# A change to a kernel

A Trainium2 kernel in raw Bass. Each change is traced through the code before it is run; then its result is given, and at the end why.

## The inputs

From the reference program:

~~~python
D_MODEL = 1024
BATCH = 1
SEQ = 512
DEPTH = 2
CHUNK = 64
HEAD_DIM = 64
ROPE_THETA = 10000.0
EPS = 1e-6
NEG = -1e30
SWA_WINDOW = 128
SWA_CHUNKS = SWA_WINDOW // CHUNK
SWA_Q_HEADS = 8
SWA_KV_HEADS = 2
SWA_GROUP = SWA_Q_HEADS // SWA_KV_HEADS
SWA_WIDTH = SWA_Q_HEADS * HEAD_DIM
SWA_KV_WIDTH = SWA_KV_HEADS * HEAD_DIM
SSM_WIDTH = 256
SSM_GROUP_CH = 16
SSM_GROUPS = SSM_WIDTH // SSM_GROUP_CH
SSM_STATE = 64
SSM_DT_MIN = 1e-3
SSM_DT_MAX = 1e-1
FOX_HEADS = 4
FOX_WIDTH = FOX_HEADS * HEAD_DIM
FOX_BLOCK = 128
MIX_WIDTH = SWA_WIDTH + SSM_WIDTH + FOX_WIDTH
D_FF = 2816
IN_SIZES = (SWA_WIDTH, SWA_KV_WIDTH, SWA_KV_WIDTH, SSM_WIDTH, FOX_WIDTH, FOX_WIDTH, FOX_WIDTH, FOX_HEADS)
IN_WIDTH = sum(IN_SIZES)
IN_SPLITS = tuple(int(s) for s in np.cumsum(IN_SIZES)[:-1])
MIX_SPLITS = (SWA_WIDTH, SWA_WIDTH + SSM_WIDTH)
kernel_name = "hymba_swa_s5_fox_macaron_trunk"
~~~

The reference program's inputs, by name, type and shape:

~~~text
x: float32 [1, 512, 1024]
norm_gains: float32 [2, 6, 1024]
ffn1_gate: float32 [2, 1024, 2816]
ffn1_up: float32 [2, 1024, 2816]
ffn1_down: float32 [2, 2816, 1024]
w_in: float32 [2, 1024, 1796]
swa_sinks: float32 [2, 8]
ssm_lambda_re: float32 [2, 16, 64]
ssm_lambda_im: float32 [2, 16, 64]
ssm_log_dt: float32 [2, 16]
ssm_b_re: float32 [2, 16, 64, 16]
ssm_b_im: float32 [2, 16, 64, 16]
ssm_c_re: float32 [2, 16, 16, 64]
ssm_c_im: float32 [2, 16, 16, 64]
ssm_d: float32 [2, 256]
ssm_glu_w: float32 [2, 256, 256]
ssm_glu_b: float32 [2, 256]
fox_f_bias: float32 [2, 4]
mix_norm_gain: float32 [2, 1024]
w_out: float32 [2, 1024, 1024]
ffn2_gate: float32 [2, 1024, 2816]
ffn2_up: float32 [2, 1024, 2816]
ffn2_down: float32 [2, 2816, 1024]
~~~

## The kernel

This version passes the check below. Parts that the changes do not touch are left out, as marked.

~~~python
from contextlib import ExitStack
import numpy as np
import concourse.bass as bass
from concourse import mybir
F32 = mybir.dt.float32
F32R = mybir.dt.float32r
BF16 = mybir.dt.bfloat16
I32 = mybir.dt.int32
ALU = mybir.AluOpType
ACT = mybir.ActivationFunctionType
AX = mybir.AxisListType
P = 128
SEQ = 512
D_MODEL = 1024
DEPTH = 2
N_MLOAD = 2
D_FF = 2816
KD = D_MODEL // P
KF = D_FF // P
KH = KF // 2
TOK = SEQ // P
HD = 64
# ... lines 23 to 27 left out
EPS = 1e-6
NEG = -1e30
SCALE = HD ** -0.5
LAG_N, LAG_T, LAG_PV = 2, 3, 4
PROBS = 3
# ... lines 33 to 39 left out
SET_J = 8
# ... lines 41 to 50 left out
RAW_SLOTS, SPLIT_SLOTS = 4, 2
N_GU, N_DOWN, N_IN, N_OUT = 2 * KF, 2 * KD, 16, KD
# ... lines 53 to 55 left out
U_OUT = U_IN + N_IN
U_GU2 = U_OUT + N_OUT
U_DOWN2 = U_GU2 + N_GU
U_LAYER = U_DOWN2 + N_DOWN
STAGE_UNIT = (U_GU1, U_IN, U_GU2)
STAGE_X = (0, 1, 3)
STAGE_GAIN = (0, 2, 4)
X_SIG, X_QA, X_ROT, X_QF = 2, 3, 4, 5
# ... lines 64 to 74 left out
ITEM_CHUNKS = 4
# ... lines 76 to 83 left out
def bank_of(m):
    if m in IN_BANK0:
        return 0, IN_BANK0.index(m)
    if m in IN_BANK1:
        return 1, IN_BANK1.index(m)
    return {2: 2, 3: 3, 4: 5, 5: 6, TILE["kc0"]: 7, TILE["qc1"]: 6}[m], None
def gu_slot(u, s=1):
    if u >= 4:
        return u % 2
# ... lines 93 to 98 stand in the diff
    return (1, 0, X_ROT, X_QA)[i] if i < 4 else (i + 1) % 2
def out_bank(d):
    return (6, 1, 2, 3, 4, 5, 2, 5)[d]
def gu_pair(f):
    return f if f < 4 else f % 2
def ahead(s, i):
    pi = s % 3
    half = pi == 1 and i in (2, 3)
# ... lines 107 to 109 left out
def n_first(s):
    return 5 if s % 3 == 1 else 4
# ... lines 112 to 138 left out
def build(nc, x, norm_gains, ffn1_gate, ffn1_up, ffn1_down, w_in, swa_sinks, lam_re, lam_im, log_dt,
# ... lines 140 to 146 left out
    with ExitStack() as ctx:
        def sb(name, shape, dt=F32):
            return ctx.enter_context(nc.sbuf_tensor(name, shape, dt))
        def sem(name):
            return ctx.enter_context(nc.semaphore(name))
        hT = sb("hT", [P, KD, SEQ])
        with ExitStack() as alias:
            hrow = alias.enter_context(nc.sbuf_tensor("hrow", [P, KD, SEQ], F32))
        xl = sb("xl", [P, KD, SEQ], F32R)
        with ExitStack() as alias:
            yF = alias.enter_context(nc.sbuf_tensor("yF", [P, KD, SEQ], F32))
        xh = sb("xh", [P, KD, SEQ], F32R)
        raw = sb("raw", [P, RAW_SLOTS, KH, P])
# ... lines 160 to 166 left out
        sq = sb("sq", [P, 2, SEQ])
        acc = sb("acc", [P, SEQ])
        rstd = sb("rstd", [P, SEQ])
        prm = sb("prm", [P, R_A])
        ident = sb("ident", [P, P])
        identb = sb("identb", [P, P], BF16)
        maskb = sb("maskb", [P, K_COS - K_CAUSAL], BF16)
        ones = sb("ones", [P, P])
# ... lines 175 to 185 left out
        stat = sb("stat", [P, PROBS, 3 * ITEM_CHUNKS])
        rrow = sb("rrow", [P, TOK])
        sb("pad", [P, PAD])
        with ExitStack() as inside:
            Hh = inside.enter_context(nc.sbuf_tensor("Hh", [P, KF, SEQ], F32R))
            Hl = inside.enter_context(nc.sbuf_tensor("Hl", [P, KF, SEQ], F32R))
        with ExitStack() as alias:
            alias.enter_context(nc.sbuf_tensor("par_head", [P, 8, SEQ], F32))
            par = alias.enter_context(nc.sbuf_tensor("par", [P, 2, SEQ], F32))
            maskf = alias.enter_context(nc.sbuf_tensor("maskf", [P, K_COS - K_CAUSAL], F32))
            alias.enter_context(nc.sbuf_tensor("par_rest", [P, 12 * SEQ - (K_COS - K_CAUSAL)], F32))
            xrow = alias.enter_context(nc.sbuf_tensor("xrow", [P, KD, SEQ], F32))
        with ExitStack() as setup:
            def at(name, shape):
                return setup.enter_context(nc.sbuf_tensor(name, shape, F32))
# ... lines 201 to 257 left out
        ps = [ctx.enter_context(nc.psum_tensor(f"ps{b}", [P, SEQ], F32)) for b in range(8)]
# ... lines 259 to 262 left out
        SET_BANK = (4, 5)
        BU_BANK, POST_BANK, PRE_BANK = (6, 7), 6, 7
        DOWN = (4, 5)
# ... lines 266 to 272 stand in the diff
        w_split = sem("weight_split_ready")
        unit_done = sem("unit_multiplied")
        gu_free = sem("gate_up_banks_free")
# ... lines 276 to 279 left out
        h_lo = sem("ffn_inside_split_ready")
        sq_rdy = sem("square_of_output_ready")
        yv = sem("gained_output_ready")
# ... lines 283 to 293 left out
        y_used = sem("output_bank_used")
        post_sum = sem("post_norm_sum_ready")
        post_r = sem("post_norm_rstd_ready")
        h_new = sem("residual_tile_ready")
# ... lines 298 to 304 left out
        ln_rdy = sem("norm_logarithm_ready")
# ... lines 306 to 371 left out
        gl_v = sem("glu_step_by_vector")
        gl_a = sem("glu_step_by_scalar")
        gl_lg = sem("glu_logits_ready")
# ... lines 375 to 383 stand in the diff
        def view2(t):
            return t.rearrange("p a b -> p (a b)")
        def w_high(slot, k0, k1):
            return wh[:, slot, k0:k1, :] if slot < SPLIT_SLOTS else (whx, whq, whr, whf)[slot - SPLIT_SLOTS][:, k0:k1, :]
        def w_low(slot, k0, k1):
            return wl[:, slot, k0:k1, :] if slot < SPLIT_SLOTS else (wlx, wlq, wlr, wlf)[slot - SPLIT_SLOTS][:, k0:k1, :]
        def w_tile(high, slot, k):
            return (w_high if high else w_low)(slot, k, k + 1).rearrange("p a n -> p (a n)")
        @block.sync
        def _(sp):
# ... lines 394 to 398 left out
            sp.dma_start(par[0:96, 0, 0:P], norm_gains.rearrange("l g (k p) -> (l g k) p", p=P)).then_inc(s_in, 16)
            sp.dma_start(ident[:, :], const[:, K_ID:K_ID + P]).then_inc(s_in, 16)
            def late_params():
                sp.dma_start(par[R_LRE:R_LRE + 16, 1, 0:P],
                             lam_re.rearrange("l (t g) s -> (l t) (g s)", g=2)).then_inc(s_par, 16)
                sp.dma_start(par[R_LIM:R_LIM + 16, 1, 0:P],
                             lam_im.rearrange("l (t g) s -> (l t) (g s)", g=2)).then_inc(s_par, 16)
                sp.dma_start(par[R_LDT:R_LDT + 16, 1, P:P + 2],
                             log_dt.rearrange("l (t g) -> (l t) g", g=2)).then_inc(s_par, 16)
                sp.dma_start(par[R_B:R_B + 16, 1, 0:P], mix_gain.rearrange("l (k p) -> (l k) p", p=P)).then_inc(s_par, 16)
                sp.dma_start(par[R_B + 16:R_C, 1, 0:P], glu_b.rearrange("l (k p) -> (l k) p", p=P)).then_inc(s_par, 16)
                sp.dma_start(maskf[:, :], const[:, K_CAUSAL:K_COS]).then_inc(s_par, 16)
            def load(n, slot, dst, src):
                sp.wait_ge(w_split, n + 1)
                sp.sem_inc(sp_gate, 1)
# ... lines 414 to 419 stand in the diff
                    for i in range(4):
                        if i == 2:
                            x_half(1)
                        if i:
                            load(i, i, raw[:, i, 0:KD, :], columns((gate, up)[i % 2], l, slice(i // 2 * P, i // 2 * P + P)))
                    late_params()
                with sp.Fori(1 if first else 0, KF // 2) as j:
# ... lines 427 to 432 stand in the diff
                        load(l * U_LAYER + j * 4 + base_down + i, i, raw[:, i, :, :],
                             down[bass.ds(l, 1), rows, bass.ds(j * (2 * P) + (i // 2) * P, P)]
                             .rearrange("a (k p) f -> p (a k) f", p=P))
            def mixer_params(l):
                sp.wait_ge(y_used, l * (3 * KD) + KD + 2)
                sp.dma_start(view2(cosr[:, :, :]), const[:, K_COS:K_ALL]).then_inc(m_load, 16)
                sp.dma_start(gluw[:, :, :], glu_w[bass.ds(l, 1)].rearrange("a (k p) n -> p (a k) n", p=P)).then_inc(m_load, 16)
            for l in range(DEPTH):
                ffn_loads(l, U_GU1, U_DOWN1, ffn1_gate, ffn1_up, ffn1_down)
                for m, (_, c0) in enumerate(COLS):
# ... lines 443 to 446 left out
                    for h in range(nu):
                        u = u0 + h
                        load(l * U_LAYER + U_IN + u, u % 4, raw[:, u % 4, 0:nk, :],
                             w_in[bass.ds(l, 1), h * nk * P:(h + 1) * nk * P, c0:c0 + P]
                             .rearrange("a (k p) f -> p (a k) f", p=P))
                with sp.Fori(0, N_OUT // 4) as j:
                    for i in range(4):
                        load(l * U_LAYER + j * 4 + U_OUT + i, i, raw[:, i, 0:KD, :],
# ... lines 455 to 464 stand in the diff
            pe.wait_ge(dve_c, 1)
            for _ in range(SPIN_START):
                pe.matmul(ps[0][:, 0:P], ones[:, :], ones[:, :], start=True, stop=True, skip_group_check=True)
            def turn_x(k):
                if k >= 4:
                    pe.wait_ge(s_in2[1], 16)
                    pe.wait_ge(h_new, k - 3)
# ... lines 472 to 477 left out
            def turn_params():
                pe.wait_ge(s_set, 1)
                pe.wait_ge(h_new, 4)
                pe.transpose(ps[7][:, 0:R_C], par[0:R_C, 1, 0:P], ident[0:R_C, 0:R_C]).then_inc(s_set2, 1)
            pe.wait_ge(s_in, 16 * 2)
            pe.transpose(ps[3][:, 0:96], par[0:96, 0, 0:P], ident[0:96, 0:96]).then_inc(s_set2, 1)
# ... lines 484 to 497 left out
            def first_four(cols, xn, s):
                seen = set()
                order = FIRST if s else FIRST0
                if s:
                    for cols_h in (FIRST_HALF, SECOND_HALF):
                        first = cols_h is FIRST_HALF
                        for k in range(HALVED):
# ... lines 505 to 508 left out
                            for u in ALL4:
# ... lines 510 to 513 left out
                                pe.matmul(bank, w_tile(True, cols[u][1], k), xh[:, k, cols_h], start=(first and k == 0), stop=False,
                                          skip_group_check=True)
# ... lines 516 to 560 left out
            def post_sum_first(s):
                pe.wait_ge(sq_h0, s + 1)
                pe.matmul(ps[POST_BANK][:, FIRST_HALF], ones[:, :], sq[:, 1, FIRST_HALF], start=False, stop=True,
                          skip_group_check=True).then_inc(post_h0, 1)
            def post_sum_second(s):
                pe.wait_ge(sq_rdy, s * KD + KD)
                pe.matmul(ps[POST_BANK][:, SECOND_HALF], ones[:, :], sq[:, 1, SECOND_HALF], start=False, stop=True,
                          skip_group_check=True).then_inc(post_sum, 1)
# ... lines 569 to 590 left out
            def ffn(l, base_gu, base_down, f_ffn, d_base):
                pi = 2 * f_ffn
                tiles = l * (2 * KF) + f_ffn * KF
                n0 = l * U_LAYER + base_gu
                pe.wait_ge(gu_free, tiles + 2)
                first_four([(n0 + i, gu_slot(i, l * 3 + pi), 1) for i in range(4)], l * 4 + STAGE_X[pi], l * 3 + pi)
                for u in range(4, 8):
                    if u == 6:
                        pe.wait_ge(pre_r, l * 3 + pi + 1)
                    unit_x(n0 + u, gu_slot(u), ps[2 * gu_pair(u // 2) + u % 2][:, :])
                    if u == 4 and l * 3 + pi:
                        pre_norm(l * 3 + pi)
                def four(j, step_of, first=False):
                    for i in range(4):
                        if i % 2 == 0:
                            pe.wait_ge(gu_free, tiles + 3 + i // 2 if first else j * 2 + (tiles + i // 2 + 1))
# ... lines 607 to 619 stand in the diff
                def half_products(f, k, slot, b, cols_h):
                    bank = ps[b][:, cols_h]
                    pe.matmul(bank, wh[:, slot, k, :], Hh[:, f, cols_h], start=(f == 0), stop=False, skip_group_check=True)
                    pe.matmul(bank, wh[:, slot, k, :], Hl[:, f, cols_h], start=False, stop=False, skip_group_check=True)
                    return pe.matmul(bank, wl[:, slot, k, :], Hh[:, f, cols_h], start=False, stop=(f == KF - 1),
                                     skip_group_check=True)
                def down_halves(i, slot):
                    s = l * 3 + 2 * f_ffn
                    if i == 2:
# ... lines 629 to 631 left out
                        mm.then_inc(unit_done, 1)
# ... lines 633 to 641 left out
                    mm.then_inc(unit_done, 1)
                def down_pair(j, peeled, halves=False):
                    for i in range(4):
                        n = j * 4 + (l * U_LAYER + base_down + i)
                        if i % 2 == 0:
                            pe.wait_ge(y_used, j * 2 + (l * (3 * KD) + d_base + i // 2 + 1))
                        pe.wait_ge(w_split, n + RAW_SLOTS + 1)
                        if peeled and i < 2:
                            pe.wait_ge(h_lo, l * (2 * KF) + f_ffn * KF + (i + 1) * KH)
                        slot = down_slot(i)
                        if halves and i >= 2:
                            down_halves(i, slot)
                            continue
                        bank = ps[DOWN[i // 2]][:, :]
                        for k in range(KH):
                            f = (i % 2) * KH + k
                            pe.matmul(bank, wh[:, slot, k, :], Hh[:, f, :], start=(f == 0), stop=False)
# ... lines 659 to 712 stand in the diff
                    b, place = bank_of(m)
                    if place is not None:
                        pe.wait_ge(proj_free[b], l * len((IN_BANK0, IN_BANK1)[b]) + place + 1)
# ... lines 716 to 721 left out
                def project_part(m, q0, q1):
                    b, place = bank_of(m)
                    u = units_of(m)[0]
                    if q0 == 0:
# ... lines 726 to 730 left out
                        pe.wait_ge(w_split, base + u + RAW_SLOTS + 1)
# ... lines 732 to 932 left out
                for b, cols_h in LAST:
                    bank = ps[b][:, cols_h]
                    for k in range(KD):
# ... lines 936 to 940 left out
                        mm = pe.matmul(bank, w_tile(False, slot, k), xh[:, k, cols_h], start=False, stop=(k == KD - 1),
                                       skip_group_check=True)
# ... lines 943 to 949 left out
        def _(act):
            act.dma_start(raw[:, 0, 0:KD, :], ffn1_gate[0:1, :, 0:P].rearrange("a (k p) f -> p (a k) f", p=P)).then_inc(landed[0], 16)
            def function_set(which):
                act.add_instruction(mybir.InstLoadActFuncSet(name=nc.get_next_instruction_name(),
                                                             act_func_set_id=which))
# ... lines 955 to 968 left out
            def split_unit(n, slot, nk=KD, occupant=2, k0=0):
                split(n, n // 4, n % 4, slot, nk, occupant, k0)
            def split_ahead(s, i):
                n, slot, k0, k1, since = ahead(s, i)
                split_unit(n, slot, k1, since, k0)
            def root(total, width, r, lns, ln_count, done):
                act.activation(r, total, ACT.Ln, bias=eps_t[:, :], scale=1.0 / width).then_inc(lns, 1)
                act.wait_ge(lns, ln_count)
                act.activation(r, r, ACT.Exp, scale=-0.5).then_inc(done, 1)
            def x_half(s, d, cols_h, ready, count, done):
                l, pi = s // 3, s % 3
                act.wait_ge(ready, count)
                act.activation(xh[:, d, cols_h], hT[:, d, cols_h], ACT.Copy,
                               scale=prm[:, bass.ds(l * 48 + STAGE_GAIN[pi] * KD + d, 1)]).then_inc(done, 1)
            def square_half(s, last_unit, which):
                b, cols_h = LAST[which]
                if which:
                    act.wait_ge(unit_done, last_unit + SPLIT_SLOTS + 1)
                else:
                    act.wait_ge(d_half, s + 1)
# ... lines 989 to 998 stand in the diff
                x_half(s + 1, 0, FIRST_HALF, h_new0, s * HALVED + 1, x_hi0)
                square_half(s, l * U_LAYER + STAGE_UNIT[pi] - 1, 1)
                x_half(s + 1, 1, FIRST_HALF, h_new0, s * HALVED + 2, x_hi0)
                act.wait_ge(post_sum, s + 1)
                root(ps[POST_BANK][:, SECOND_HALF], D_MODEL, rstd[:, SECOND_HALF], ln_rdy, s * 2 + 2, post_r)
                x_half(s + 1, 2, FIRST_HALF, h_new0, s * HALVED + 3, x_hi0)
            def square_in(s, d):
                if s == 0:
                    act.wait_ge(h_new, d + 1)
                if d >= 2:
                    act.wait_ge(sq_sum, s * (KD - 1) + max(1, d - 2))
                act.activation(sq[:, d % 2, :], hT[:, d, :], ACT.Square).then_inc(psq, 1)
            def pre_norm(s):
# ... lines 1012 to 1014 left out
                for d in range(HALVED, KD if s else 0):
                    act.wait_ge(h_new, s * KD + d + 1)
                    act.activation(xh[:, d, :], hT[:, d, :], ACT.Copy,
                                   scale=prm[:, bass.ds(l * 48 + STAGE_GAIN[pi] * KD + d, 1)]).then_inc(x_hi, 1)
# ... lines 1019 to 1033 left out
            def square_out(dn, last_unit, bank):
                act.wait_ge(unit_done, last_unit + SPLIT_SLOTS + 1)
                act.wait_ge(y_used, dn + 1)
                act.activation(sq[:, bank % 2, :], ps[bank][:, :], ACT.Square).then_inc(sq_rdy, 1)
            def ssm_matrix(l, step):
                act.wait_ge(z_mm, l * STEPS + step + 1)
                bank = ps[SET_BANK[step % 2]]
                if step == 0:
                    for h in range(2):
                        r = slice(64 * h, 64 * h + 64)
                        act.activation(cblk[r, :, :, 1 - h, :].rearrange("p r t c -> p (r t) c"),
                                       ident[r, 0:16].unsqueeze(1).to_broadcast([64, 2 * ST, 16]), ACT.Copy,
                                       scale=0.0).then_inc(act_c, 1)
                        for ri in range(2):
                            src = bank[r, ri * 2 * P:(ri + 1) * 2 * P].rearrange("p (t g c) -> p t g c", g=2, c=16)
                            act.activation(cblk[r, ri, :, h, :], src[:, :, h, :], ACT.Copy,
                                           scale=-1.0 if ri else 1.0).then_inc(act_c, 1)
                    for ri in range(2):
                        for h in range(2):
                            r = slice(64 * h, 64 * h + 64)
                            src = bank[r, ri * 2 * P:(ri + 1) * 2 * P].rearrange("p (t g c) -> p t g c", g=2, c=16)
                            last = act.activation(cT[r, ri, :, :], src[:, :, h, :], ACT.Copy, scale=-1.0 if ri else 1.0)
                            last.then_inc(z_ev if ri and h else act_c, 1)
                elif step <= 4:
                    if step == 2:
                        act.wait_ge(z_zero, (l + 1) * 64)
                    if step >= 3:
                        act.wait_ge(z_st[step % 2], l * 32 + 16)
# ... lines 1062 to 1071 stand in the diff
                    act.activation(sig[:, 1, :], sig[:, 0, :], ACT.Silu).then_inc(si_a, 1)
                def high(fn, b, f_slice):
                    act.wait_ge(h_full, fn + 1)
                    act.activation(Hh[:, f_slice, :], full[:, b:b + 1, :], ACT.Copy).then_inc(h_hi, 1)
                tiles = l * (2 * KF) + f_ffn * KF
                n0 = l * U_LAYER + base_gu
                for f in range(4):
                    silu(tiles + f)
                    if f == 0:
                        act.wait_ge(unit_done, n0 + 3 + SPLIT_SLOTS + 1)
# ... lines 1082 to 1086 left out
                def four(j, step_of, i0=0, free=None):
                    for i in range(i0, 4):
                        if i in step_of:
                            ssm_matrix(l, step_of[i])
                        split(j * 4 + (n0 + i), j + n0 // 4, i, gu_slot(4 + i), KD)
                        f = j * 2 + (i // 2 - 1)
                        if i % 2 == 0:
                            silu(f + tiles)
                        else:
# ... lines 1096 to 1137 stand in the diff
                    act.wait_ge(unit_done, base + units_of(m)[0] + SPLIT_SLOTS + 1)
                    if r:
                        act.wait_ge(qk_rdy, l * (1 + SWA_PAIRS) + r)
                    for q in range(4):
                        o = 32 * (q ^ 1)
                        act.activation(sig[o:o + 32, 1, :], ps[bank_of(m)[0]][32 * q:32 * q + 32, :],
                                       ACT.Copy).then_inc(swp if q == 3 else act_c, 1)
                def values(v):
                    act.wait_ge(vt_mm, l * 3 + v + 1)
                    dst = va[:, :, :] if v == 0 else vc[:, v - 1, :, :]
                    act.activation(view2(dst), ps[VT_BANK[v]][:, :], ACT.Copy).then_inc(v_rdy, 1)
                    if v == 0:
                        act.wait_ge(vs_mm, l + 1)
                        act.activation(kz[:, 2, 0:(TOK - 1) * P], ps[VS_BANK][:, 0:(TOK - 1) * P], ACT.Copy).then_inc(vs_rdy, 1)
                def forget():
                    r = slice(CUM0, P)
                    act.wait_ge(f_x, l + 1)
                    act.activation(full[r, 0, :], full[r, 1, :], ACT.Abs, bias=fbias[r, bass.ds(l, 1)]).then_inc(f_e, 1)
                    act.wait_ge(f_e, l * 2 + 1)
                    act.activation(full[r, 0, :], full[r, 0, :], ACT.Exp, scale=-1.0).then_inc(f_e, 1)
# ... lines 1158 to 1171 left out
                def exps(n):
# ... lines 1173 to 1175 left out
                    if kind == "swa":
                        for cc, _ in chunks_of(i):
                            act.activation(prob[:, b, cc * P:(cc + 1) * P], ps[S_BANK[n % 2]][:, cc * P:(cc + 1) * P], ACT.Exp,
                                           bias=stat[:, b, cc:cc + 1], accum_out=stat[:, b, 4 + cc:5 + cc]).then_inc(act_c, 1)
                        act.activation(stat[:, b, 8:12], stat[:, b, 0:4], ACT.Exp, bias=sinks[:, l, j:j + 1]).then_inc(s_exp, 1)
                    else:
                        nk = len(keys) * P
                        act.activation(prob[:, b, 0:nk], ps[S_BANK[n % 2]][:, 0:nk], ACT.Exp,
                                       bias=stat[:, b, 0:1], accum_out=stat[:, b, 2:3]).then_inc(s_exp, 1)
# ... lines 1185 to 1299 left out
            act.activation(ssm[:, 3, :], ssm[:, 2, :], ACT.Exp).then_inc(s_act0, 1)
# ... lines 1301 to 1303 left out
            for l in range(DEPTH):
                pre_norm(l * 3)
                ffn(l, U_GU1, U_DOWN1, 0, 0)
                post_norm(l * 3)
                pre_norm(l * 3 + 1)
                mixer(l)
# ... lines 1310 to 1316 stand in the diff
            steps = [0]
            def link(ins):
                steps[0] += 1
                ins.then_inc(dve_c, 1)
                dve.wait_ge(dve_c, steps[0])
            dve.sem_inc(w_split, RAW_SLOTS)
            dve.sem_inc(gu_free, 2)
            dve.sem_inc(y_used, 2)
            dve.sem_inc(proj_free[0], 1)
            dve.sem_inc(proj_free[1], 1)
            V.memset(ones[:, :], 1.0).then_inc(dve_c, 1)
            V.memset(eps_t[:, :], EPS).then_inc(dve_c, 1)
# ... lines 1329 to 1381 left out
            def low_unit(n, slot, nk=KD, k0=0):
                low(n, n % 4, slot, nk, k0)
            def low_ahead(s, i):
                n, slot, k0, k1, _ = ahead(s, i)
                low_unit(n, slot, k1, k0)
# ... lines 1387 to 1400 left out
            def out_last(l, dn, y, d, half, bank, which):
                dve.wait_ge(sq_rdy, dn + 1)
                V.tensor_scalar(y, ps[bank][:, :], prm[:, bass.ds(l * 48 + which * KD + d, 1)], half,
                                ALU.mult, ALU.mult).then_inc(yv, 1)
                dve.wait_ge(yv, dn + 1)
                dve.sem_inc(y_used, 1)
# ... lines 1407 to 1415 left out
            def out_half(s, y, half, gain, which):
                b, cols_h = LAST[which]
                if which:
                    dve.wait_ge(sq_rdy, s * KD + KD)
                else:
                    dve.wait_ge(sq_h0, s + 1)
                V.tensor_scalar(y(KD - 1, cols_h), ps[b][:, cols_h], prm[:, bass.ds(s // 3 * 48 + gain * KD + KD - 1, 1)], half,
                                ALU.mult, ALU.mult).then_inc(yv if which else yv_h0, 1)
# ... lines 1424 to 1457 left out
            def ffn(l, base_gu, base_down, f_ffn, d_base, post_gain):
                def silu(fn, b, between, late=None):
                    V.tensor_tensor(sig[:, 0, :], ps[2 * b][:, :], rstd[:, :], ALU.mult).then_inc(si_v, 1)
                    between()
                    dve.wait_ge(si_a, fn + 1)
                    V.tensor_tensor(sig[:, 1, :], sig[:, 1, :], rstd[:, :], ALU.mult).then_inc(si_v, 1)
                    if late is not None:
                        late()
                def times_up(fn, fb, b, n_up):
                    dve.wait_ge(unit_done, n_up + SPLIT_SLOTS + 1)
                    dve.wait_ge(si_v, fn * 2 + 2)
                    V.tensor_tensor(full[:, fb, :], ps[2 * b + 1][:, :], sig[:, 1, :], ALU.mult).then_inc(h_full, 1)
                    dve.wait_ge(h_full, fn + 1)
                    dve.sem_inc(gu_free, 1)
                def low_h(fn, b, f_slice):
                    dve.wait_ge(h_hi, fn + 1)
                    V.tensor_tensor(Hl[:, f_slice, :], full[:, b:b + 1, :], Hh[:, f_slice, :].bitcast(F32),
                                    ALU.subtract).then_inc(h_lo, 1)
# ... lines 1476 to 1515 left out
                def four(j, i0=0, set_up=False):
                    for i in range(i0, 4):
                        n = j * 4 + (n0 + i)
                        if set_up and j == SET_J - 1 and i == 2:
                            dve.wait_ge(z_done, l + 1)
                        low(n, i, gu_slot(4 + i), KD)
                        f = j * 2 + (i // 2 - 1)
                        fb = 1 - i // 2
                        b = 1 - i // 2
                        step = 4 * j + i - POWER_AT if set_up else -1
                        def between():
                            low_h(f + (tiles - 1), 1 - fb, bass.ds(f - 1, 1))
                            if 0 <= step < 12:
                                powers_step(step)
                        if i % 2 == 0:
                            dve.wait_ge(unit_done, n - 2 + SPLIT_SLOTS + 1)
                            silu(f + tiles, b, between)
                        else:
                            times_up(f + tiles, fb, b, n - 2)
                            if 0 <= step < 12:
                                powers_step(step)
# ... lines 1537 to 1542 left out
                fn = tiles + KF - 1
                def down_pair(j, peeled):
                    for i in range(4):
                        n = j * 4 + (l * U_LAYER + base_down + i)
                        low(n, i, down_slot(i), KH)
                        if peeled and i == 0:
                            dve.wait_ge(unit_done, l * U_LAYER + base_gu + N_GU - 2 + SPLIT_SLOTS + 1)
                            silu(fn, gu_pair(KF - 1), lambda: low_h(fn - 1, 0, bass.ds(KF - 2, 1)))
                            times_up(fn, 1, gu_pair(KF - 1), l * U_LAYER + base_gu + N_GU - 1)
                            low_h(fn, 1, bass.ds(KF - 1, 1))
                        if i % 2 == 1 and not (peeled and i == 1):
                            d = j * 2 + (i // 2 - 1)
# ... lines 1555 to 1570 stand in the diff
                def complete(m):
                    u0, nu = units_of(m)
                    dve.wait_ge(unit_done, base + u0 + nu - 1 + SPLIT_SLOTS + 1)
# ... lines 1574 to 1578 left out
                def rotate(m, r, scale, outs):
# ... lines 1580 to 1584 left out
                    for dst, rows in outs[:-1]:
                        V.tensor_tensor(dst, sig[rows, 0, :], sig[rows, 1, :], ALU.add).then_inc(dve_c, 1)
                        steps[0] += 1
                    dst, rows = outs[-1]
                    V.tensor_tensor(dst, sig[rows, 0, :], sig[rows, 1, :], ALU.add).then_inc(qk_rdy, 1)
# ... lines 1590 to 1602 left out
                def fox_tile(m, order):
                    complete(m)
                    name = COLS[m][0]
                    dst, scale = (qf, SCALE) if name[0] == "q" else (kf, 1.0)
# ... lines 1607 to 1609 left out
                    for a in range(2):
                        rows = slice(HD * a, HD * a + HD)
# ... lines 1612 to 1787 left out
            def x_start(k):
# ... lines 1789 to 1792 left out
                V.tensor_copy(hT[:, k, :], src).then_inc(h_new, 1)
# ... lines 1794 to 1805 left out
            for l in range(DEPTH):
                ffn(l, U_GU1, U_DOWN1, 0, 0, 1)
                post_norm(l * 3, lambda d, c: yF[:, d, c], 0.5, 1)
                mixer(l)
                post_norm(l * 3 + 1, lambda d, c: yM[:, d, c], 1.0, 3)
# ... lines 1811 to 1822 stand in the diff
            def await_(semaphore, value):
                pool.wait_ge(semaphore, value)
                pool.sem_inc(pool_gate, 1)
# ... lines 1826 to 1947 left out
            for l in range(DEPTH):
# ... lines 1949 to 1982 left out
                by_chunk = mix_y[l].rearrange("m (g h) (j c) -> h (m g) j c", g=8, j=CL)
                for j in range(CL):
                    pool.dma_start(by_chunk[:, :, j, :], u8[16 * j:16 * j + 16, :, :]).then_inc(y_st, 16)
# ... lines 1986 to 1991 stand in the diff
OUT_AT = {20: (0,), 21: (1,), 22: (2,), 23: (3,), 25: (4,), 26: (5,)}
SPIN_HOLE = 8
SUM_AT_K = (3, 2)
# ... lines 1995 to 2030 left out
~~~

## The check

Each version is built for the chip and then run in the instruction-level simulator with its race detector on. The run must end, and the outputs must be finite and agree with the reference within bounds. A version can fail by a data race, a semaphore race, a deadlock, NaN or inf, wrong values, a read of memory that it has not written, or a refusal by the build. The simulator fills memory that was never written with NaN and refuses most reads of bytes that still belong to an earlier tile.

## Change 1, to the kernel above

~~~diff
--- before.py
+++ after.py
@@ -93,6 +93,8 @@
     return ((X_QF, X_SIG, X_QA, X_ROT) if s else (0, X_SIG, 1, X_QA))[u] if s % 3 == 0 else (X_QA, X_SIG, X_ROT, X_QF)[u]
 def in_slot(u):
     return (X_SIG, X_QF, X_QA, X_QA, X_ROT)[u] if u < 5 else (u + 1) % 2
+def row_slot(f):
+    return X_SIG if f == ROWS_FROM else f % 2
 def down_slot(i):
     return i % 2
 def out_slot(i):
@@ -266,7 +268,6 @@
         LAST = ((5, FIRST_HALF), (7, SECOND_HALF))
         SPIN_BANK = 4
         GLU_BANK = (5, 7)
-        ROW_BANK = ((0, 1), (2, 3), (7, 4), (5, 6))
         BRANCH = ((6, 0, 3, 4 * P), (5, 4, 5, 2 * P), (7, 6, 7, 2 * P))
         landed = [sem(f"weight_landed{i}") for i in range(RAW_SLOTS)]
         w_hi = sem("weight_hi_ready")
@@ -375,9 +376,15 @@
         gl_mm = sem("glu_multiplied")
         br_ln = sem("branch_logarithm_ready")
         br_r = sem("branch_rstd_ready")
+        row_gain = sem("gain_row_landed")
+        row_mm = sem("rows_multiplied")
+        row_y = sem("gained_rows_ready")
+        row_sq = sem("row_squares_summed")
+        row_bias = sem("first_half_of_row_sum_ready")
+        row_ln = sem("row_logarithm_ready")
+        row_r = sem("row_rstd_ready")
         s_hrow = sem("residual_rows_transposed")
         s_hcopy = sem("residual_rows_copied")
-        s_row = sem("output_rows_transposed")
         s_rowc = sem("output_rows_ready")
         s_out = sem("output_stored")
         block = ctx.enter_context(nc.Block())
@@ -414,6 +421,16 @@
                 sp.dma_start(dst, src).then_inc(landed[slot], 16)
             def columns(w, l, c0):
                 return w[bass.ds(l, 1), :, c0].rearrange("a (k p) f -> p (a k) f", p=P)
+            def row_loads(l, down):
+                def rows_of(f):
+                    return down[l, f * P:(f + 1) * P, :].rearrange("p (k n) -> p k n", n=P)
+                n = l * U_LAYER + U_DOWN2
+                for f in range(KF):
+                    load(n + f, f % 4, raw[:, f % 4, 0:KD, :], rows_of(f))
+                    if f == 7:
+                        sp.wait_ge(unit_done, l * U_LAYER + U_GU2 + N_GU + SPLIT_SLOTS)
+                        sp.dma_start(yF[:, 0:2, :].rearrange("p a n -> p (a n)"),
+                                     norm_gains[l, 5, :].unsqueeze(0).to_broadcast([P, D_MODEL])).then_inc(row_gain, 16)
             def ffn_loads(l, base_gu, base_down, gate, up, down):
                 first = l == 0 and base_gu == U_GU1
                 if first:
@@ -427,6 +444,9 @@
                     for i in range(4):
                         load(l * U_LAYER + j * 4 + base_gu + i, i, raw[:, i, 0:KD, :],
                              columns((gate, up)[i % 2], l, bass.ds(j * (2 * P) + (i // 2) * P, P)))
+                if l == DEPTH - 1 and base_gu == U_GU2:
+                    row_loads(l, down)
+                    return
                 with sp.Fori(0, KD // 2) as j:
                     for i in range(4):
                         rows = slice((i % 2) * KH * P, (i % 2 + 1) * KH * P)
@@ -455,10 +475,10 @@
                              columns(w_out, l, bass.ds(j * (4 * P) + i * P, P)))
                 ffn_loads(l, U_GU2, U_DOWN2, ffn2_gate, ffn2_up, ffn2_down)
             for t in range(TOK):
-                sp.wait_ge(s_rowc, 2 * t + 2)
-                sp.dma_start(out[0, t * P:(t + 1) * P, :],
-                             hrow[:, 2 * t:2 * t + 2, :].rearrange("p a n -> p (a n)")).then_inc(s_out, 16)
-            sp.wait_ge(s_out, 16 * TOK)
+                for half in range(2):
+                    sp.wait_ge(s_rowc, 2 * t + half + 1)
+                    sp.dma_start(out[0, t * P:(t + 1) * P, half * SEQ:(half + 1) * SEQ], hrow[:, 2 * t + half, :]).then_inc(s_out, 16)
+            sp.wait_ge(s_out, 16 * 2 * TOK)
         @block.tensor
         def _(pe):
             pe.sem_inc(unit_done, SPLIT_SLOTS)
@@ -607,13 +627,19 @@
                         unit_x(j * 4 + (n0 + i), gu_slot(4 + i), ps[2 * (i // 2) + i % 2][:, :])
                         if i in step_of:
                             ssm_matrix(l, step_of[i])
+                        if last and j * 4 + i in TURN_UNITS:
+                            residual_rows(TURN_UNITS.index(j * 4 + i))
+                last = l == DEPTH - 1 and f_ffn == 1
                 def steps(j):
                     return {u - 4 * j: step for u, step in STEP_UNIT.items()} if f_ffn == 0 else {}
                 four(2, steps(2), True)
                 if f_ffn == 0:
                     for j in range(3, SET_J):
                         four(j, steps(j))
-                with pe.Fori(3 if f_ffn else SET_J, KF // 2) as j:
+                if last:
+                    four(3, {})
+                last = False
+                with pe.Fori(4 if l == DEPTH - 1 and f_ffn else 3 if f_ffn else SET_J, KF // 2) as j:
                     four(j, {})
                 if f_ffn == 0:
                     pe.wait_ge(z_ev, (l + 1) * STEPS)
@@ -659,54 +685,53 @@
                             pe.matmul(bank, wh[:, slot, k, :], Hl[:, f, :], start=False, stop=False)
                             mm = pe.matmul(bank, wl[:, slot, k, :], Hh[:, f, :], start=False, stop=(f == KF - 1))
                         mm.then_inc(unit_done, 1)
-                last = l == DEPTH - 1 and f_ffn == 1
+                def rows_unit(f, t, half):
+                    bank = ps[2 * t + half][:, :]
+                    k0, tok = half * (KD // 2), slice(t * P, (t + 1) * P)
+                    high, low = (w(row_slot(f), k0, k0 + KD // 2).rearrange("p k n -> p (k n)") for w in (w_high, w_low))
+                    pe.matmul(bank, Hh[:, f, tok], high, start=(f == 0), stop=False, skip_group_check=True)
+                    pe.matmul(bank, Hh[:, f, tok], low, start=False, stop=False, skip_group_check=True)
+                    return pe.matmul(bank, Hl[:, f, tok], high, start=False, stop=(f == KF - 1), skip_group_check=True)
+                def rows_ready(f):
+                    pe.wait_ge(h_lo, tiles + f + 1)
+                    pe.wait_ge(w_split, n1 + f + RAW_SLOTS + 1)
+                def down_rows():
+                    pe.wait_ge(s_hcopy, KD)
+                    for f in range(2):
+                        rows_ready(f)
+                        for t in (2, 3):
+                            for half in range(2):
+                                rows_unit(f, t, half)
+                    pe.wait_ge(gu_free, tiles + KF + 2)
+                    for f in range(ROWS_FROM):
+                        rows_ready(f)
+                        for t in range(2 if f < 2 else TOK):
+                            for half in range(2):
+                                mm = rows_unit(f, t, half)
+                        mm.then_inc(unit_done, 1)
+                    for t in range(TOK):
+                        for half in range(2):
+                            for f in range(ROWS_FROM, KF):
+                                rows_ready(f)
+                                mm = rows_unit(f, t, half)
+                            mm.then_inc(row_mm, 1)
+                n1 = l * U_LAYER + base_down
+                if l == DEPTH - 1 and f_ffn:
+                    down_rows()
+                    return
                 down_pair(0, True)
-                if last:
-                    residual_rows((0, 1))
-                    down_pair(1, False)
-                    residual_rows((2, 3))
-                with pe.Fori(2 if last else 1, KD // 2 if last else KD // 2 - 1) as j:
+                with pe.Fori(1, KD // 2 - 1) as j:
                     down_pair(j, False)
-                if last:
-                    output_rows(l * (3 * KD) + d_base)
-                else:
-                    down_pair(KD // 2 - 1, False, True)
-            def residual_rows(ts):
-                pe.wait_ge(h_new, DEPTH * 3 * KD)
-                pe.wait_ge(gu_free, DEPTH * 2 * KF + 2)
-                for t in ts:
-                    if t >= 2:
-                        pe.wait_ge(s_hcopy, 2 * t - 2)
-                    for half in range(2):
-                        for k in range(4):
-                            mm = pe.transpose(ps[2 * (t % 2) + half][:, k * P:(k + 1) * P],
-                                              hT[:, 4 * half + k, t * P:(t + 1) * P], ident[:, :])
-                        mm.then_inc(s_hrow, 1)
-            def output_rows(dn):
-                def turn_y(t, half):
-                    for k in range(4):
-                        mm = pe.transpose(ps[ROW_BANK[t][half]][:, k * P:(k + 1) * P],
-                                          yF[:, 4 * half + k, t * P:(t + 1) * P], ident[:, :])
-                    mm.then_inc(s_row, 1)
-                pe.wait_ge(s_hcopy, 2 * TOK)
-                pe.wait_ge(yv, dn + 4)
-                for t in range(3):
-                    turn_y(t, 0)
-                pe.wait_ge(y_used, dn + KD + 1)
-                for t in range(TOK):
-                    pe.matmul(ps[POST_BANK][:, t:t + 1], acc[:, t * P:(t + 1) * P], ones[:, 0:1],
-                              start=(t == 0), stop=False, skip_group_check=True)
-                pe.wait_ge(sq_rdy, dn + KD)
-                for t in range(TOK):
-                    mm = pe.matmul(ps[POST_BANK][:, t:t + 1], sq[:, 1, t * P:(t + 1) * P], ones[:, 0:1],
-                                   start=False, stop=True, skip_group_check=True)
-                mm.then_inc(post_sum, 1)
-                pe.wait_ge(y_used, dn + KD + 2)
-                for t in range(3):
-                    turn_y(t, 1)
-                turn_y(3, 0)
-                pe.wait_ge(post_r, 3 * DEPTH)
-                turn_y(3, 1)
+                down_pair(KD // 2 - 1, False, True)
+            def residual_rows(batch):
+                pe.wait_ge(h_new, (DEPTH * 3 - 1) * KD)
+                pe.wait_ge(gu_free, (DEPTH * 2 - 1) * KF + 6)
+                for k in range(4 * batch, 4 * batch + 4):
+                    if k >= 4:
+                        pe.wait_ge(s_hcopy, k - 3)
+                    for t in range(TOK):
+                        mm = pe.transpose(ps[4 + k % 4][:, t * P:(t + 1) * P], hT[:, k, t * P:(t + 1) * P], ident[:, :])
+                    mm.then_inc(s_hrow, 1)
             def mixer(l):
                 base = l * U_LAYER + U_IN
                 def bank_free(m):
@@ -989,10 +1014,6 @@
                     act.wait_ge(y_used, s * KD + KD)
                 act.activation(sq[:, 1, cols_h], ps[b][:, cols_h], ACT.Square).then_inc(sq_rdy if which else sq_h0, 1)
             def post_norm(s):
-                if s + 1 == 3 * DEPTH:
-                    act.wait_ge(post_sum, s + 1)
-                    root(ps[POST_BANK][:, 0:TOK], D_MODEL, rrow[:, :], ln_rdy, s * 2 + 2, post_r)
-                    return
                 l, pi = (s + 1) // 3, (s + 1) % 3
                 act.wait_ge(post_h0, s + 1)
                 root(ps[POST_BANK][:, FIRST_HALF], D_MODEL, rstd[:, FIRST_HALF], ln_h0, s + 1, post_r0)
@@ -1062,10 +1083,10 @@
                     act.activation(evict[:, step % 2, :], bank[:, :], ACT.Copy).then_inc(z_ev, 1)
                 else:
                     act.activation(resp[:, :, :].rearrange("p g c -> p (g c)"), bank[:, 0:2 * P], ACT.Copy).then_inc(z_ev, 1)
-            def residual_rows(t):
-                for half in range(2):
-                    act.wait_ge(s_hrow, 2 * t + half + 1)
-                    act.activation(hrow[:, 2 * t + half, :], ps[2 * (t % 2) + half][:, :], ACT.Copy).then_inc(s_hcopy, 1)
+            def residual_rows(batch):
+                for k in range(4 * batch, 4 * batch + 4):
+                    act.wait_ge(s_hrow, k + 1)
+                    act.activation(hT[:, k, :], ps[4 + k % 4][:, :], ACT.Copy).then_inc(s_hcopy, 1)
             def ffn(l, base_gu, base_down, f_ffn, d_base):
                 def silu(fn):
                     act.wait_ge(si_v, fn * 2 + 1)
@@ -1096,42 +1117,62 @@
                             if i == 1 and free is not None:
                                 act.wait_ge(z_done, free)
                             high(f + tiles, 1 - i // 2, bass.ds(f, 1))
+                        if last and j * 4 + i - 2 in TURN_UNITS:
+                            residual_rows(TURN_UNITS.index(j * 4 + i - 2))
+                last = l == DEPTH - 1 and f_ffn == 1
                 def steps(j):
                     return {u + 3 - 4 * j: step for u, step in STEP_UNIT.items()} if f_ffn == 0 else {}
                 four(2, steps(2), 2)
                 if f_ffn == 0:
                     for j in range(3, SET_J):
                         four(j, steps(j), 0, l + 1 if j == SET_J - 1 else None)
-                with act.Fori(3 if f_ffn else SET_J, KF // 2) as j:
+                if last:
+                    four(3, {})
+                last = False
+                with act.Fori(4 if l == DEPTH - 1 and f_ffn else 3 if f_ffn else SET_J, KF // 2) as j:
                     four(j, {})
                 fn = tiles + KF - 1
-                def down_pair(j, peeled, rows=()):
+                def down_rows():
+                    n = l * U_LAYER + base_down
+                    for f in range(KF):
+                        if f == ROWS_FROM:
+                            act.wait_ge(h_lo, tiles + KF)
+                        split_unit(n + f, row_slot(f), KD, 4 if f > ROWS_FROM + 1 else 2)
+                        if f == 0:
+                            silu(fn)
+                            function_set(EXP_LN_SET)
+                            high(fn, 1, bass.ds(KF - 1, 1))
+                    for t in range(TOK):
+                        for half in range(2):
+                            act.wait_ge(row_mm, 2 * t + half + 1)
+                            act.activation(sq[:, half, :], ps[2 * t + half][:, :], ACT.Square,
+                                           accum_out=stat[:, 0, 2 * t + half:2 * t + half + 1]).then_inc(row_sq, 1)
+                        act.wait_ge(row_bias, t + 1)
+                        act.wait_ge(row_sq, 2 * t + 2)
+                        act.activation(rrow[:, t:t + 1], stat[:, 0, 2 * t + 1:2 * t + 2], ACT.Ln,
+                                       bias=stat[:, 1, t:t + 1], scale=1.0 / D_MODEL).then_inc(row_ln, 1)
+                        act.wait_ge(row_ln, t + 1)
+                        act.activation(rrow[:, t:t + 1], rrow[:, t:t + 1], ACT.Exp, scale=-0.5).then_inc(row_r, 1)
+                def down_pair(j, peeled):
                     for i in range(4):
                         n = j * 4 + (l * U_LAYER + base_down + i)
                         split(n, j + (l * U_LAYER + base_down) // 4, i, down_slot(i), KH)
-                        if i == 1:
-                            for t in rows:
-                                residual_rows(t)
                         if peeled and i == 0:
                             silu(fn)
                             function_set(EXP_LN_SET)
                             high(fn, 1, bass.ds(KF - 1, 1))
                         if i % 2 == 1 and not (peeled and i == 1):
                             square_out(j * 2 + (l * (3 * KD) + d_base + i // 2 - 1), n - 2, DOWN[1 - i // 2])
-                last = l == DEPTH - 1 and f_ffn == 1
+                if l == DEPTH - 1 and f_ffn:
+                    down_rows()
+                    return
                 down_pair(0, True)
-                if last:
-                    down_pair(1, False, (0, 1))
-                    down_pair(2, False, (2, 3))
-                with act.Fori(3 if last else 1, KD // 2) as j:
+                with act.Fori(1, KD // 2) as j:
                     down_pair(j, False)
                 s = l * 3 + 2 * f_ffn
-                if s + 1 < 3 * DEPTH:
-                    for i in range(n_first(s + 1)):
-                        split_ahead(s + 1, i)
-                    square_half(s, l * U_LAYER + base_down + N_DOWN - 1, 0)
-                else:
-                    square_out(l * (3 * KD) + d_base + KD - 1, l * U_LAYER + base_down + N_DOWN - 1, DOWN[1])
+                for i in range(n_first(s + 1)):
+                    split_ahead(s + 1, i)
+                square_half(s, l * U_LAYER + base_down + N_DOWN - 1, 0)
             def mixer(l):
                 base = l * U_LAYER + U_IN
                 def swap(m, r):
@@ -1310,7 +1351,8 @@
                 post_norm(l * 3 + 1)
                 pre_norm(l * 3 + 2)
                 ffn(l, U_GU2, U_DOWN2, 1, 2 * KD)
-                post_norm(l * 3 + 2)
+                if l < DEPTH - 1:
+                    post_norm(l * 3 + 2)
         @block.vector
         def _(dve):
             V = nc.vector
@@ -1555,16 +1597,40 @@
                             out_tile(l, d + (l * (3 * KD) + d_base),
                                      yF[:, bass.ds(d, 1), :].rearrange("p a n -> p (a n)"), d, 0.5,
                                      DOWN[1 - i // 2], post_gain, peeled)
+                def down_rows():
+                    n = l * U_LAYER + base_down
+                    for f in range(KF):
+                        low_unit(n + f, row_slot(f))
+                        if f == 0:
+                            dve.wait_ge(unit_done, l * U_LAYER + base_gu + N_GU - 2 + SPLIT_SLOTS + 1)
+                            silu(fn, gu_pair(KF - 1), lambda: low_h(fn - 1, 0, bass.ds(KF - 2, 1)))
+                            times_up(fn, 1, gu_pair(KF - 1), l * U_LAYER + base_gu + N_GU - 1)
+                            low_h(fn, 1, bass.ds(KF - 1, 1))
+                    dve.wait_ge(row_gain, 16)
+                    for t in range(TOK):
+                        for half in range(2):
+                            dve.wait_ge(row_sq, 2 * t + half + 1)
+                            V.scalar_tensor_tensor(hrow[:, 2 * t + half, :], ps[2 * t + half][:, :], 0.5, yF[:, half, :],
+                                                   ALU.mult, ALU.mult).then_inc(row_y, 1)
+                            if half == 0:
+                                V.tensor_scalar(stat[:, 1, t:t + 1], stat[:, 0, 2 * t:2 * t + 1], 1.0 / D_MODEL, EPS,
+                                                ALU.mult, ALU.add).then_inc(row_bias, 1)
+                        dve.wait_ge(row_r, t + 1)
+                        for half in range(2):
+                            dve.wait_ge(row_y, 2 * t + half + 1)
+                            y = hrow[:, 2 * t + half, :].rearrange("p (k n) -> p k n", n=P)
+                            V.scalar_tensor_tensor(y, y, rrow[:, t:t + 1], hT[:, 4 * half:4 * half + 4, t * P:(t + 1) * P],
+                                                   ALU.mult, ALU.add).then_inc(s_rowc, 1)
+                if l == DEPTH - 1 and f_ffn:
+                    down_rows()
+                    return
                 down_pair(0, True)
                 with dve.Fori(1, KD // 2) as j:
                     down_pair(j, False)
                 s = l * 3 + 2 * f_ffn
-                if s + 1 < 3 * DEPTH:
-                    for i in range(n_first(s + 1)):
-                        low_ahead(s + 1, i)
-                    out_half(s, lambda d, c: yF[:, d, c], 0.5, post_gain, 0)
-                else:
-                    out_last(l, l * (3 * KD) + d_base + KD - 1, yF[:, KD - 1, :], KD - 1, 0.5, DOWN[1], post_gain)
+                for i in range(n_first(s + 1)):
+                    low_ahead(s + 1, i)
+                out_half(s, lambda d, c: yF[:, d, c], 0.5, post_gain, 0)
             def mixer(l):
                 base = l * U_LAYER + U_IN
                 mlink = link
@@ -1811,12 +1877,6 @@
                 ffn(l, U_GU2, U_DOWN2, 1, 2 * KD, 5)
                 if l < DEPTH - 1:
                     post_norm(l * 3 + 2, lambda d, c: yF[:, d, c], 0.5, 5)
-            dve.wait_ge(post_r, 3 * DEPTH)
-            for t in range(TOK):
-                for half in range(2):
-                    dve.wait_ge(s_row, half * 3 + t + 1 if t < 3 else 7 + half)
-                    V.scalar_tensor_tensor(hrow[:, 2 * t + half, :], ps[ROW_BANK[t][half]][:, :], rrow[:, t:t + 1],
-                                           hrow[:, 2 * t + half, :], ALU.mult, ALU.add).then_inc(s_rowc, 1)
         @block.gpsimd
         def _(pool):
             G = nc.gpsimd
@@ -1986,6 +2046,8 @@
                 await_(y_st, (l + 1) * (16 * CL))
                 pool.dma_start(us[:, :, :], mix_y[l].rearrange("m p n -> p m n")).then_inc(y_ld, 16)
 EXP_LN_SET, SILU_SET = 6, 18
+ROWS_FROM = KF - 3
+TURN_UNITS = (11, 13)
 SPIN_START = 12
 SPLIT_BEHIND = {0: (4, 5), 4: (6,), 5: (7,)}
 OUT_SPLIT_AT = {13: 0, 18: 1, 22: 2, 23: 3}
~~~

### Trace

1. Hunks in order.
- `row_slot`: split slot per row unit, X_SIG for f = ROWS_FROM, otherwise f % 2.
- `ROW_BANK` and `s_row` go; seven `row_*` semaphores come.
- SP: `row_loads` replaces the last down loads (22 units of 128 hidden rows) and loads the gain into yF[:, 0:2]. The output goes out in halves.
- PE: the last ffn turns hT through banks 4-7 at units 11 and 13. `down_rows` replaces the down pairs, using all eight banks.
- ACT: last `post_norm` branch gone, `residual_rows` writes hT, and `down_rows` adds squares, Ln and Exp on stat and rrow.
- DVE: `down_rows` does low splits, gained rows in hrow, the bias, and the final sum. The old tail is gone.
- Constants: ROWS_FROM = 19, TURN_UNITS = (11, 13).

2. Numbering. N_GU = 44 and N_DOWN = 16, so U_IN = 60, U_OUT = 76, U_GU2 = 84, U_DOWN2 = 128, U_LAYER = 144. Row units for l = 1 are 272..293. 272 is a multiple of 4, so raw slot f % 4 equals n % 4, as `split_unit` assumes. Units past 288 collide with nothing, since no later layer exists. `load` waits `w_split >= n + 1`, with four credits given at the start: raw slot f % 4 is reloaded after unit f-4 is split.

3. Split slots. Default occupant 2: f = 0 replaces the last-but-one gate/up unit, in slot 0 (`u % 2`). f = 18 waits for 16. f = 19 goes to X_SIG and waits for unit 17. f = 20 in slot 0 has previous holder 18, occupant 2, because 20 > 20 is false. f = 21 in slot 1 has previous holder 17, since 19 went elsewhere, and occupant 4 gives 17. PE increments `unit_done` for f = 0..18 only, so does any split wait for a unit of 19 or later? The highest asked for is 18. The body of `split` is left out; this reading follows its arguments.

4. X_SIG storage. Its name suggests sig, perhaps with full; the allocation is left out. ACT waits `h_lo, tiles + KF` before splitting f = 19. The last sig read is `times_up(fn)` and the last read of full is `low_h(fn)`, whose completion is that increment. DVE's low half comes after ACT's high half through the usual low path.

5. Gain load. From the allocation order hrow shares xl's address and yF shares xh's. SP at f = 7 waits `unit_done >= 144 + 84 + 44 + 2 = 274`: two start credits plus units through 271, which is every gate/up matmul. Can that block? Row loads 0..7 are already issued and gate/up units need none beyond their own, so PE gets there. DVE waits `row_gain, 16`, the full DMA count. The gain row index is 5, matching `post_gain` 5, and the broadcast source only repeats reads.

6. The hT turn on PE. `(DEPTH * 3 - 1) * KD` = 40, while `pre_norm` for s = 5 awaits `s * KD + d + 1`, up to 48. So this wait alone does not cover stage 5's hT; could PE read an old tile? It is issued after unit 11. Units 0..11 have already multiplied all eight k tiles of xh, and ACT creates those from hT after `h_new` up to 48 for later d, and after the halved signals for the first ones. The hidden x waits are not printed, but without them the gate/up products themselves would be unordered. The turn lies behind them, so the weak number does no harm.

7. Banks for the turn. `gu_free >= 3 * 22 + 6 = 72` with tiles = 66 and two credits means f = 0..3 are consumed, and f = 2, 3 held banks 4-7. Later f use pairs 0 and 1. Both engines finish f = 0..3 before the split of unit 10, so no cycle arises. Batch 0: k = 0..3 into banks 4..7. Batch 1: k = 4 waits `s_hcopy >= 1`, k = 7 waits 4.

8. ACT's places. j = 3, i = 1 gives 12 + 1 - 2 = 11, batch 0; i = 3 gives 13, batch 1. Split of unit 13 needs unit 11 done, which PE increments before its turn. PE after unit 13 needs copies 1..4, made by ACT straight after i = 1. Split of unit 15 needs unit 13, already done. No loop of waits. The in-place copy to hT[:, k, :] follows `s_hrow`, attached to the last of the four transposes; the Trainium skill's TensorE page says matmuls complete in program order, so all four reads are over. Other stage 5 readers made x tiles or squares before these units. The loops then start at 4 on PE and ACT, and DVE still runs from 3: the same units in total for each. `last = False` precedes the dynamic loop, so `index` sees no register.

9. `down_rows` on PE. `s_hcopy >= 8` frees banks 4-7. f = 0, 1 go to t = 2, 3, while DVE may read banks 2 and 3 for f = 21 of gate/up: disjoint banks. `gu_free >= 66 + 24 = 90` then proves all 22 tiles consumed before banks 0-3 are written. Second loop: f = 0, 1 for t = 0, 1; f = 2..18 for all t. Third: f = 19..21. Each bank receives f = 0..21 once, with start on f = 0 and stop on 21. One group fills a whole bank, so, by the Trainium skill's PSUM page, a start clears only its own bank's bits.

10. Operands. Hh[:, f, tok] is [128 hidden, 128 tokens]; w_high slice 0:4 or 4:8 flattens to [128 hidden, 512]; output [128 tokens, 512] fills one 2 KiB bank. Products are high·high, high·low, low·high, as before. Raw rows hold hidden f*128 + p, matching Hh's partitions. `rows_ready` asks h_lo for f and `w_split = n1 + f + 5`, unit f split given four credits.

11. Could ACT and PE stall at the start? ACT splits f = 0, then silu(fn) and high; DVE lows f = 0, then silu, times_up, low_h in matching order. PE needs w_split for f = 1, which comes after these and depends on gate/up units only. ACT's split of f = 2 needs PE unit 0, reached after gu_free 90, already in reach. Closed.

12. Statistics. ACT square of bank 2t + half after `row_mm`, sum in stat[:, 0, 2t + half] (largest 7 of 12 columns). DVE's bias is s0/1024 + EPS after `row_sq >= 2t + 1`. Ln(s1/1024 + bias) then Exp(-0.5·) gives the right rstd. For t = 0: ACT waits row_bias 1, which DVE produces in half 0 without awaiting row_r; DVE waits row_r 1 afterwards. For t = 3: row_bias 4, row_sq 8, row_r 4. DVE reads a bank only after its row_sq, so ACT and DVE never share one.

13. Final sum. hrow[:, 2t + half] = 0.5 · y · gain, then times rrow[:, t] plus hT[:, 4half:4half+4, tP:(t+1)P]. After the turn hT[token, k, t*P + n] is feature k*128 + n of token t*128 + p, so [P, 4, 128] matches. ACT's hT writes reach DVE through s_hcopy, PE, row_mm, row_sq. DVE awaits its own `row_y`. One PSUM input at most, the other in SBUF.

14. Output and removed waits. SP waits `s_rowc >= 2t + half + 1`, increments in that same order, and ends at 16 · 8. No printed waiter remains for post_sum, post_r, sq_rdy or y_used of stage 5. EXP_LN_SET is loaded after the last Silu, before Ln and Exp; Copy during the turn is filler in every set.

15. Weighing. No fault stands. The riskiest new access is the in-place overwrite of hT in mid-ffn, closed by `mm.then_inc(s_hrow, 1)` behind units that consumed every x tile; next is the X_SIG slot, closed by `act.wait_ge(h_lo, tiles + KF)`. Remaining doubt lies in left-out aliases and the body of `split`. The forecast is a pass.

Verdict before the run: it passes the check (chance of passing: 84 in 100).

### Result

The version passed the check.

## Why change 1 passed

A near version failed with a data race:

~~~text
PsumBankConflict: PSUM bank conflict (core 0): Activation READ(ps0) and the earlier DVE READ(ps0) both use PSUM bank 0, partitions 0-31, and nothing orders them: the earlier instruction is DVE instruction #1334 and engine Activation is only synchronized with DVE instructions through #1333.
[cut]
~~~

From that version to this one:

~~~diff
--- before.py
+++ after.py
@@ -1610,9 +1610,8 @@
                     for t in range(TOK):
                         for half in range(2):
-                            dve.wait_ge(row_mm, 2 * t + half + 1)
+                            dve.wait_ge(row_sq, 2 * t + half + 1)
                             V.scalar_tensor_tensor(hrow[:, 2 * t + half, :], ps[2 * t + half][:, :], 0.5, yF[:, half, :],
                                                    ALU.mult, ALU.mult).then_inc(row_y, 1)
                             if half == 0:
-                                dve.wait_ge(row_sq, 2 * t + 1)
                                 V.tensor_scalar(stat[:, 1, t:t + 1], stat[:, 0, 2 * t:2 * t + 1], 1.0 / D_MODEL, EPS,
                                                 ALU.mult, ALU.add).then_inc(row_bias, 1)
~~~

The easiest place to break is the tail, where both ACT and DVE read each finished bank `ps[2 * t + half]`. ACT squares it after `act.wait_ge(row_mm, 2 * t + half + 1)`. DVE multiplies it by the gain only after `dve.wait_ge(row_sq, 2 * t + half + 1)`, and `row_sq` is incremented by that same square. The two reads of a bank are therefore ordered, and while DVE reads one bank ACT can only be on a later one.

The near version let DVE start on `row_mm`, the same signal ACT waits for. Its `row_sq` wait stood after the PSUM read and covered only the statistic. The message reports Activation READ(ps0) and DVE READ(ps0) with nothing ordering them. These are likely the `ACT.Square` and the `scalar_tensor_tensor` of t = 0, half = 0, since #1334 is not tied to a line.

The deciding rule is that two engines may not be in one PSUM bank and quadrant at once, reads included. The message applies it, and the Trainium skill's PSUM page states it, with an error status and wrong data measured on trn2 for a ScalarE read beside a VectorE read. This kernel was not run on a chip.

PE is kept off as well: `row_mm` for a bank comes from that bank's last matmul, and later matmuls go to other banks.

The trace in hindsight. The forecast was right. Step 12 decided it: "DVE reads a bank only after its row_sq, so ACT and DVE never share one" is exactly the ordering that the near version lacked. Step 15 nevertheless ranked the hT overwrite and the X_SIG slot as riskiest and did not mention this pair. The numbers recount: 274, 72, 90, rows 272..293, slot waits for units 16, 17 and 18. Step 3 rested on the left-out body of `split`, step 4 on the left-out allocation behind X_SIG, step 6 on left-out x waits, and step 8 on the left-out start of DVE's loop. The pass settles those doubts for the simulator only.

To carry over. When a change has ScalarE and VectorE both read a finished PSUM bank, check that one waits on the other's completion; a shared wait on the matmul's semaphore orders neither read against the other.
